# A change to a kernel

A Trainium2 kernel in raw Bass. Each change is traced through the code before it is run; then its result is given, and at the end why.

## The inputs

From the reference program:

~~~python
D_MODEL = 1024
BATCH = 1
SEQ = 256
DEPTH = 2
GRID_W = 64
CTX_LEN = 256
N_MIXERS = 3
Q_BLOCK = 128
ROPE_THETA = 10000.0
NORM_EPS = 1e-6
N_MOD = 6
MLA_HEADS = 8
MLA_Q_LORA = 512
MLA_KV_LORA = 256
MLA_NOPE = 128
MLA_ROPE = 64
MLA_V = 128
CONV_WIDTH = 3
CONV_DIM = D_MODEL
GQA_HEADS = 16
GQA_KV_HEADS = 8
GQA_HEAD_DIM = 128
MOE_GROUPS = 4
MOE_EXPERTS_PER_GROUP = 8
MOE_EXPERTS = MOE_GROUPS * MOE_EXPERTS_PER_GROUP
MOE_TOP_K = 2
MOE_FF = 512
MOE_BLOCK = 128
N_A_LAYERS = DEPTH // 2
N_B_LAYERS = DEPTH - N_A_LAYERS
RMS_EPS = 1e-6
GATED_NORM_EPS = 1e-5
SSM_EXPAND = 2
SSM_D_INNER = SSM_EXPAND * D_MODEL
SSM_HEAD_DIM = 64
SSM_N_HEADS = SSM_D_INNER // SSM_HEAD_DIM
SSM_N_GROUPS = 8
SSM_D_STATE = 128
SSM_CONV = 4
SSM_CHUNK = 128
SSM_CONV_DIM = SSM_D_INNER + 2 * SSM_N_GROUPS * SSM_D_STATE
SSM_IN_DIM = SSM_D_INNER + SSM_CONV_DIM + SSM_N_HEADS
ATT_PATTERNS = ((128, 1), (512, 4), (2048, 16))
ATT_N_GROUPS = len(ATT_PATTERNS)
ATT_HEAD_DIM = 128
def setup_inputs(seed=0):
    out = dict(first_inputs(seed))
    for name, value in second_inputs(seed + 1).items():
        if name != "x":
            out[name + "_2"] = value
    return out
def setup_inputs(seed=0):
    import zlib
    import numpy as np
    out = dict(_drawn_inputs(seed))
    spreads = {}
    factors = {'mla_g_q': 8.0,
     'mla_g_kv': 5.9,
     'a_norm_2': 3.796,
     'ssm_conv_b_2': 4.102,
     'ssm_d_2': 53.328,
     'ssm_norm_2': 5.718,
     'kv_norm_2': 8.0,
     'b_norm_2': 8.0,
     'ffn_norm_2': 5.367}
    for name, (base, spread) in spreads.items():
        noise = np.random.default_rng([zlib.crc32(name.encode()), seed]).standard_normal(out[name].shape)
        drawn = base * np.exp(spread * noise) if base else spread * noise
        out[name] = __import__('jax').numpy.asarray(drawn.astype(out[name].dtype))
    for name, factor in factors.items():
        out[name] = (out[name] * factor).astype(out[name].dtype)
    return out
~~~

## The kernel

This version passes the check below. Parts that the changes do not touch are left out, as marked.

~~~python
import itertools
from contextlib import ExitStack
import numpy as np
import concourse.bass as bass
from concourse import mybir
from concourse.alu_op_type import AluOpType as ALU
F32 = mybir.dt.float32
F32R = mybir.dt.float32r
I32 = mybir.dt.int32
U32 = mybir.dt.uint32
ACT = mybir.ActivationFunctionType
AX = mybir.AxisListType
P = 128
# ... lines 14 to 18 left out
KD = D // P
# ... lines 20 to 23 left out
MLA_HEADS = 8
# ... lines 25 to 31 left out
GROUPS = 4
PER_GROUP = 8
ROUTES = 1 + GROUPS
EXPERTS = GROUPS * PER_GROUP
FF = 512
KF = FF // P
# ... lines 38 to 49 left out
ATT_HEADS = 8
# ... lines 51 to 67 left out
    at, out = 0, {}
# ... lines 69 to 75 left out
    at, out = 0, {}
# ... lines 77 to 80 left out
MATS = ["ident", "ones_1024", "ones_512", "ones_256", "ones", "before", "upto"]
# ... lines 82 to 86 left out
    def up(self, *key):
        self.n += self.step
        if key:
            self.mark(*key)
        return self.sem, self.step
    def mark(self, *key):
        assert self.known or key not in self.values, key
        assert not self.known or self.values[key] == self.n, key
        self.values[key] = self.n
    def at(self, *key):
        return self.sem, self.values[key] if self.known else 1
# ... lines 98 to 104 left out
    def wait_ge(self, sem, value):
        if value > self.passed.get(sem, 0):
            self.passed[sem] = value
            self.engine.wait_ge(sem, value)
# ... lines 109 to 117 left out
class Arena:
    def __init__(self, tensor, size, rounded):
        self.tensor, self.size, self.at, self.rounded = tensor, size, 0, rounded
    def take_twins(self, *shape):
        at = self.at
        plain = self.take(*shape)
        self.at = at
        return plain, self.take(*shape, tensor=self.rounded)
    def take_rounded(self, *shape):
        return self.take(*shape, tensor=self.rounded)
    def take(self, *shape, tensor=None):
        n = int(np.prod(shape))
        view = shaped((tensor or self.tensor)[:, self.at:self.at + n], shape)
        self.at += n
        assert self.at <= self.size, (self.at, self.size)
        return view
# ... lines 134 to 145 left out
        self.psum, self.first, self.table = psum, first, {}
        self.restart()
    def restart(self):
        self.turn, self.held, self.emptied = 0, set(), [self.first] * len(self.psum)
# ... lines 150 to 153 left out
        (before, name), self.emptied[b], self.table[key] = self.emptied[b], (signal, key), b
# ... lines 155 to 159 left out
    def of(self, *key):
        return self.psum[self.table[key]]
# ... lines 162 to 164 left out
        self.slots, self.rounded = zip(*[k.twins(f"ring_{i}", [P, SLOT]) for i in range(RING)])
# ... lines 166 to 183 left out
class Chunk:
# ... lines 185 to 211 left out
    def round_scalar(self, e, w):
# ... lines 213 to 215 left out
        e.activation(ring.rounded[(self.number + 1) % RING][:, 0:n].bitcast(F32R), ring.slots[self.number % RING][:, 0:n],
                     ACT.Copy).then_inc(*self.k.act.up("high", self.name))
# ... lines 218 to 223 left out
    def round_piece_scalar(self, e, w, q):
# ... lines 225 to 227 left out
        e.activation(ring.rounded[(self.number + 1) % RING][:, cols].bitcast(F32R), ring.slots[self.number % RING][:, cols],
                     ACT.Copy).then_inc(*self.k.act.up("high", self.name, q))
# ... lines 230 to 244 left out
        self.first = name[-1] * n_k
# ... lines 246 to 257 left out
class Modulation:
    def __init__(self, k, layer, first, steps, row):
        self.k, self.layer, self.first, self.end, self.row = k, layer, first, first + steps, row
# ... lines 261 to 265 left out
    def step_tensor(self, e, w, at, turn=True):
        k, chunk = self.k, self.chunks[at]
        bank, emptied = k.banks.next(k.act, "mod row", self.layer, at)
# ... lines 269 to 280 left out
        bank, emptied = k.banks.next(k.dve, "mod part", self.layer, at)
# ... lines 282 to 288 left out
    def step_scalar(self, e, w, at):
# ... lines 290 to 293 left out
        bank = k.banks.of("mod row", self.layer, at)
        e.activation(self.row(at), bank[:, :], ACT.Copy).then_inc(*k.act.up("mod row", self.layer, at))
# ... lines 296 to 314 left out
class Squares:
# ... lines 316 to 320 left out
    def square_scalar(self, e, w, n, value, ready):
        k = self.k
        w.wait_ge(*ready)
        if n >= len(self.buffers):
            w.wait_ge(*k.pe.at("sum", self.name, n - len(self.buffers)))
        self.square(e, n, value).then_inc(*k.act.up("square", self.name, n))
    def open_tensor(self, e, w):
        k = self.k
        _, emptied = k.banks.next(k.act, "root", self.name)
        k.banks.hold("root", self.name)
        w.wait_ge(*emptied)
    def sum(self, e, n, final):
        buf = self.buffers[n % len(self.buffers)]
        return e.matmul(self.k.banks.of("root", self.name)[:, 0:self.T], self.k.mat(f"ones_{D}"), buf, start=n == 0, stop=final)
    def tile_tensor(self, e, w, n, final):
        k = self.k
        w.wait_ge(*k.act.at("square", self.name, n))
        self.sum(e, n, final).then_inc(*k.pe.up("sum", self.name, n))
# ... lines 339 to 343 left out
class PooledSquares(Squares):
# ... lines 345 to 348 left out
    def square_scalar(self, e, w, n, value, ready):
        k = self.k
        if n == 0:
            e.activation(k.root_of_one[:, self.number:self.number + 1], k.mat("ones")[:, 0:1], ACT.Sqrt).then_inc(*k.act.up())
# ... lines 353 to 364 left out
    def tile_tensor(self, e, w, n, final):
        k = self.k
        if final:
            bank = k.banks.of("root", self.name)[:, 0:self.T]
            w.wait_ge(*k.pool.at("added", self.name, n - 1))
            e.matmul(bank, k.mat(f"ones_{D}"), self.total, start=True, stop=False)
            w.wait_ge(*k.act.at("square", self.name, n))
            e.matmul(bank, k.mat(f"ones_{D}"), self.buffers[n % 2], start=False, stop=True
                     ).then_inc(*k.pe.up("sums", self.name))
            k.banks.drop("root", self.name)
class Kernel:
    def __init__(self, nc, ctx, a):
# ... lines 377 to 380 left out
        self.constants = self.counted("constants_landed", 16)
        self.psum = [ctx.enter_context(nc.psum_tensor(f"bank_{i}", [P, BANK], F32)) for i in range(8)]
        self.banks = Banks(self.psum, (self.constants, ("constants",)))
        self.ring = Ring(self)
# ... lines 385 to 391 stand in the diff
        self.mod = self.sb("mod", [P, 2, N_MOD * KD, 2])
        self.gain = self.sb("gain", [P, 2, 2, KD, 2])
        self.silu_cond = self.sb("silu_cond", [P, KD, 32])
        self.root_of_one, self.n_pooled = self.sb("root_of_one", [P, 8]), 0
        self.twice = self.sb("twice", [P, 2, KD])
        self.arena_size = 17488
        self.arena_tensor, self.arena_rounded = self.twins("arena", [P, self.arena_size])
    def counted(self, name, step=1):
        self.signals.append(Signal(self.ctx.enter_context(self.nc.semaphore(name)), step))
        return self.signals[-1]
    def sb(self, name, shape, dt=F32):
        return self.ctx.enter_context(self.nc.sbuf_tensor(name, shape, dt))
    def twins(self, name, shape):
        at = -(-self.nc.sbuf_base // 32) * 32
        plain = self.sb(name, shape)
        return plain, self.nc.alloc_sbuf_tensor_at(name + "_rounded", shape, F32, offset=at)
# ... lines 408 to 410 left out
        at, shape = self.layout[name]
        return shaped(self.cols[:, at:at + int(np.prod(shape))], shape)
    def row(self, name):
# ... lines 414 to 420 stand in the diff
        w.wait_ge(*self.dve.at("end", name))
        w.wait_ge(*self.pool.at("end", name))
# ... lines 423 to 427 left out
    def product(self, e, out, lhs, rhs, n_k):
        for k in range(n_k):
# ... lines 430 to 436 stand in the diff
            w.wait_ge(*ready[a])
            for k in range(n_k):
# ... lines 439 to 443 left out
            ends.append(end)
        return ends
    def linear3_tensor(self, e, w, chunk, tag, first, n, values, n_k, T, empties, tiles=None, after=None):
# ... lines 447 to 488 left out
        bank, emptied = self.banks.next(self.act, "root", name)
# ... lines 490 to 518 left out
    def norm_parts_scalar(self, e, w, tag, value, high, chunk=None):
        for k in range(KD):
            w.wait_ge(*self.dve.at(tag, "value", k))
            e.activation(high(k).bitcast(F32R), value(k), ACT.Copy).then_inc(*self.act.up(tag, "high", k))
# ... lines 523 to 526 left out
    def modulated_parts_vector(self, e, w, tag, layer, T, high, low, chunk=None):
# ... lines 528 to 534 left out
        for k in range(KD):
            for c, cols in halves:
                e.scalar_tensor_tensor(self.A[:, k, cols], self.X[:, k, cols], self.gain[:, layer, 0, k, c:c + 1],
# ... lines 538 to 552 left out
    def gated_vector(self, e, w, tag, m, T, layer, j):
        out = self.banks.of(tag, m)
        w.wait_ge(*self.pe.at(tag, m))
        for c in range(T // SEQ):
            cols = slice(c * SEQ, (c + 1) * SEQ)
            end = e.scalar_tensor_tensor(self.X[:, m, cols], out[:, cols], self.mod[:, layer, j * KD + m, c:c + 1],
                                         self.X[:, m, cols], ALU.mult, ALU.add)
            end.then_inc(*self.dve.up())
        self.dve.mark(tag, m)
    def plain_vector(self, e, w, tag, m):
        w.wait_ge(*self.pe.at(tag, m))
        e.tensor_tensor(self.X[:, m, 0:SEQ], self.banks.of(tag, m)[:, 0:SEQ], self.X[:, m, 0:SEQ], ALU.add
                        ).then_inc(*self.dve.up(tag, m))
class Start:
    def __init__(self, k):
        self.k = k
    def sync(self, e, w):
        k, a = self.k, self.k.a
        e.dma_start(k.X[:, :, 0:SEQ], a["xT"].rearrange("(k p) t -> p k t", p=P)).then_inc(*k.constants.up())
        e.dma_start(k.X[:, :, SEQ:SEQ + CTX], a["ctxT"].rearrange("(k p) t -> p k t", p=P)).then_inc(*k.constants.up())
# ... lines 573 to 581 stand in the diff
        w.wait_ge(*self.k.constants.at("constants"))
        w.wait_ge(*self.k.act.at("silu cond"))
    def vector(self, e, w):
        w.wait_ge(*self.k.constants.at("constants"))
    def gpsimd(self, e, w):
        k = self.k
        e.memset(k.silu_cond[:, :, :], 0.0).then_inc(*k.pool.up("cond zero"))
        w.wait_ge(*k.constants.at("constants"))
def k_flat(view):
    return view.rearrange("p a b -> p (a b)")
class Mla:
    def __init__(self, k):
        self.k, a, T = k, k.a, SEQ + CTX
        self.T, self.tables = T, k.counted("tables_landed", 16)
        ar = k.arena()
        self.CQ = ar.take(4, SEQ)
        ar.at = 0
        self.S = [[ar.take(BANK) for _ in range(2)] for _ in range(2)]
        self.CKV, self.KPE = ar.take(2, T), ar.take(2, T)
        (self.QN, self.O_high), self.QR = ar.take_twins(MLA_HEADS, SEQ), ar.take(MLA_HEADS // 2, SEQ)
        self.squared = ar.take(2, T)
        self.V, V_rounded = ar.take_twins(4, MLA_HEADS * P)
# ... lines 604 to 614 left out
        self.first = Modulation(k, 0, 0, 4, lambda at: early[at % 2])
# ... lines 616 to 648 left out
        for at in range(4):
# ... lines 650 to 652 left out
        for at in (4, 5):
            self.rest.fetch(e, w, at)
        self.w_ukv.fetch(e, w)
        for at in range(6, 10):
# ... lines 657 to 659 left out
        for at in range(1, 6):
            self.next_layer.fetch(e, w, at)
        self.k.ring.skip()
        for at in range(6, 10):
# ... lines 664 to 670 left out
        pe, act, dve, banks = k.pe, k.act, k.dve, k.banks
        k.mean_tensor(e, w, "mla in", k.A, KD, T, D)
        for at in range(4):
# ... lines 674 to 798 left out
    def scalar(self, e, w):
        k, T = self.k, self.T
        pe, act, dve, banks = k.pe, k.act, k.dve, k.banks
        for at, n, view in ((0, SEQ, self.cos), (SEQ, SEQ, self.sin), (2 * SEQ, P, self.rot)):
            e.dma_start(view, k.a["tables"][:, at:at + n]).then_inc(*self.tables.up())
        self.tables.mark("tables")
        for i in range(KD):
            e.activation(k.A[:, i, 0:T], k.X[:, i, 0:T], ACT.Square).then_inc(*act.up("square", "mla in", i))
        k.root_scalar(e, w, "mla in", T)
        for at in range(4):
# ... lines 809 to 832 left out
        e.activation(self.raw, banks.of("ckv", 2)[:, :], ACT.Copy).then_inc(*act.up("ckv", 2))
        scale = float(MLA_NOPE + MLA_ROPE) ** -0.5
        def query(c, t):
            dst = self.QN[:, 4 * c + t, :] if t < 4 else self.QR[:, 2 * c + t - 4, :]
            w.wait_ge(*pe.at("uq", c, t))
            e.activation(dst, banks.of("uq", c, t)[:, 0:SEQ], ACT.Copy, scale=scale).then_inc(*act.up("uq", c, t))
# ... lines 839 to 881 left out
    def vector(self, e, w):
        k, T = self.k, self.T
        pe, act, dve, pool, banks = k.pe, k.act, k.dve, k.pool, k.banks
        k.root_vector(e, w, "mla in", T)
        for at in range(4):
# ... lines 887 to 938 left out
        w.wait_ge(*pool.at("kpe zero"))
# ... lines 940 to 972 left out
        last = MLA_HEADS - 1
# ... lines 974 to 976 left out
        for h in range(MLA_HEADS):
            if h == last:
# ... lines 979 to 989 left out
        for modulation, at in self.reduced_at[MLA_HEADS]:
            modulation.step_vector(e, w, at)
        self.next_layer.close_vector(e, w)
        values(last - 1)
        values(last)
# ... lines 995 to 999 left out
    def gpsimd(self, e, w):
        e.memset(self.KPE, 0.0).then_inc(*self.k.pool.up("kpe zero"))
        self.squares.add_gpsimd(e, w)
        self.k.pool.mark("end", "mla")
class Moe:
    def __init__(self, k, layer, T, cap, before):
        self.k, self.layer, self.T, self.cap, self.before, a = k, layer, T, cap, before, k.a
        self.NT = NT = T // P
# ... lines 1008 to 1011 left out
            ("matmul", 1), ("scalar", 1), ("vector", 1), ("gpsimd", 1), ("landed", 16))}
        self.flag = k.sb(f"flag_{layer}", [P, 1])
# ... lines 1014 to 1021 stand in the diff
        n_log = GROUPS + EXPERTS
        self.W = k.X[:, :, SEQ + layer * n_log:SEQ + (layer + 1) * n_log]
        mod_rows = [ar.take(512), ar.take(512)]
        self.last_steps = Modulation(k, layer, 10, 2, lambda at: mod_rows[at % 2])
        of_routes = lambda view: view.rearrange("p t (g e) -> p t g e", g=ROUTES)
# ... lines 1027 to 1033 stand in the diff
        self.back = [ar.take(T) for _ in range(2)]
        self.xt = [ar.take(KD, TEAM * cap) for _ in range(2)]
        self.h, self.ht = [ar.take(FF) for _ in range(2)], [ar.take(KF, cap) for _ in range(2)]
        self.y = [ar.take(BANK) for _ in range(2)]
        self.squares = Squares(k, ("moe", layer), SEQ, [ar.take(SEQ) for _ in range(KD)], k.twice[:, 0, :] if layer else None)
        self.gate, self.up = (a[n][layer].rearrange("x (h p j) n -> x p h j n", h=2, p=P) for n in ("moe_w_gate", "moe_w_up"))
        self.down = a["moe_w_down"][layer].rearrange("x (p k) n -> x p k n", p=P)
        self.gates, self.ups, self.downs = [], [], []
        for x in range(EXPERTS):
            for name, view, to in (("gate", self.gate, self.gates), ("up", self.up, self.ups)):
                to.append([Half(k, (name, layer, x, n), KD // 2, view[x][:, n, :, :]) for n in range(2)])
            self.downs.append([Half(k, ("down", layer, x, n), KF // 2, self.down[x][:, n * KF // 2:(n + 1) * KF // 2, :])
                               for n in range(2)])
        self.key = ("moe", layer)
    def sync(self, e, w):
        for at in (10, 11):
# ... lines 1050 to 1068 left out
        at = x % TEAM * self.cap
        return self.xt[x // TEAM % 2][:, :, at:at + self.cap]
    def acc(self, kk):
        return self.k.banks.of(self.key, "acc", kk // 2)[:, kk % 2 * SEQ:(kk % 2 + 1) * SEQ]
    def gather_tensor(self, e, out, tile, hot, mine):
        feats = slice(tile * P, (tile + 1) * P)
        for t in range(self.NT):
            for f in (self.f_high, self.f_low):
                end = e.matmul(out, f[:, t, feats].bitcast(F32R), mine[:, t, hot].bitcast(F32R),
                               start=t == 0 and f is self.f_high, stop=t == self.NT - 1 and f is self.f_low)
        return end
    def back_tensor(self, e, bank, x):
        for t in range(self.NT):
            end = self.k.turn(e, bank[:, t * P:(t + 1) * P], self.share[x][:, t, :])
        return end
    def turn_h_tensor(self, e, bank, x):
        cap = self.cap
        rows = self.h[x][0:cap, :].rearrange("r (p k) -> r k p", k=KF)
        for i in range(KF):
            end = self.k.turn(e, bank[:, i * cap:(i + 1) * cap], rows[:, i, :], cap)
        return end
    def gate_up_tensor(self, e, bank, xt, n, gate, up):
        cap, ends = self.cap, [None, None]
        for j in range(KD // 2):
            for i, (weights, rows) in enumerate(((gate, slice(cap, 2 * cap)), (up, slice(0, cap)))):
                ends[i] = e.matmul(bank[rows, :], xt[:, n * KD // 2 + j, :], weights[:, j, :],
                                   start=n == 0 and j == 0, stop=n == 1 and j == KD // 2 - 1)
        return ends
    def down_tensor(self, e, bank, x, tiles, weights):
        cap = self.cap
        for i, k in enumerate(tiles):
            for n in range(2):
# ... lines 1101 to 1116 stand in the diff
        pe, act, dve, pool, banks = k.pe, k.act, k.dve, k.pool, k.banks
        for at in (10, 11):
# ... lines 1119 to 1121 left out
        bank, emptied = banks.next(dve, key, "logits")
        w.wait_ge(*emptied)
        w.wait_ge(*self.router.at("router"))
        for t in range(NT):
# ... lines 1126 to 1130 left out
        for t in range(NT):
# ... lines 1132 to 1137 left out
        self.last_steps.turn_tensor(e, w, 10)
        self.last_steps.close_tensor(e, w)
# ... lines 1140 to 1160 stand in the diff
            w.wait_ge(*emptied)
            w.wait_ge(*dve.at(key, "f low"))
# ... lines 1163 to 1187 left out
        def down(x):
# ... lines 1189 to 1191 left out
            for half in self.downs[x]:
                w.wait_ge(*half.landed())
                tiles = range(half.first, half.first + half.n_k)
# ... lines 1195 to 1203 stand in the diff
            gate_up(x)
            if x == 0:
# ... lines 1206 to 1215 left out
        self.squares.open_tensor(e, w)
# ... lines 1217 to 1220 left out
        for b in range(KD // 2):
            banks.drop(key, "acc", b)
        pe.mark("end", key)
    def scalar(self, e, w):
        k, layer, T, NT, cap, key = self.k, self.layer, self.T, self.NT, self.cap, self.key
        pe, act, dve, banks = k.pe, k.act, k.dve, k.banks
# ... lines 1227 to 1232 left out
        for at in (10, 11):
# ... lines 1234 to 1236 left out
        for t in range(NT):
# ... lines 1238 to 1253 left out
        def result(x):
            w.wait_ge(*pe.at(key, "y", x))
            if x >= 2:
                w.wait_ge(*pe.at(key, "sum", x - 2))
            e.activation(self.y[x % 2], banks.of(key, "y", x)[:, :], ACT.Copy).then_inc(*act.up(key, "y", x))
# ... lines 1259 to 1266 left out
        else:
            e.activation(k.root_of_one[:, 7:8], k.mat("ones")[:, 0:1], ACT.Sqrt).then_inc(*act.up())
# ... lines 1269 to 1276 left out
    def vector(self, e, w):
        k, layer, T, NT, cap, key = self.k, self.layer, self.T, self.NT, self.cap, self.key
        pe, act, dve, banks = k.pe, k.act, k.dve, k.banks
# ... lines 1280 to 1291 left out
        for n in range(2):
            e.tensor_scalar(self.slots[:, n * cap:(n + 1) * cap], count[:, 0:cap], 1.0, None, ALU.add).then_inc(*dve.up())
# ... lines 1294 to 1301 left out
        logits = banks.of(key, "logits")[:, 0:NT * n_log].rearrange("p (t n) -> p t n", n=n_log)
# ... lines 1303 to 1305 left out
        def tt(out, x, y, op, *name):
            w.wait_ge(*dve.now())
            e.tensor_tensor(out, x, y, op).then_inc(*dve.up(*name))
        def reduced(out, x, op=ALU.add):
            w.wait_ge(*dve.now())
            e.tensor_reduce(out, x, AX.X, op).then_inc(*dve.up())
# ... lines 1312 to 1314 left out
        def lower(t, half):
# ... lines 1316 to 1318 left out
            dve.mark(key, "f low") if (t, half) == (NT - 1, 1) else None
        def first_max(out):
            reduced(top, score, ALU.max)
            tt(eq, score, along(top, PER_GROUP), ALU.is_equal)
            tt(eq, eq, across(across(k.row("first_8"), ROUTES), NT), ALU.mult)
            reduced(top, eq, ALU.max)
            tt(out, eq, along(top, PER_GROUP), ALU.is_equal)
        reduced(top, prob, ALU.max)
        tt(prob, prob, along(top, PER_GROUP), ALU.subtract, key, "shifted")
# ... lines 1328 to 1330 left out
        tt(prob, prob, along(total, PER_GROUP), ALU.mult)
        tt(score, prob, across(self.bias, NT), ALU.add)
# ... lines 1333 to 1335 left out
        first_max(hot[1])
        in_group = along(hot[0][:, :, 0, 0:GROUPS], PER_GROUP)
# ... lines 1338 to 1344 stand in the diff
                tt(eq, prob, hot[j], ALU.mult)
                reduced(self.weight[j], eq)
        def shared():
            tt(total, self.weight[0], self.weight[1], ALU.add)
            inverse(total)
            tt(total, total, self.weight[0][:, :, 0:1].broadcast_to([P, NT, ROUTES]), ALU.mult)
            for j in range(2):
                tt(self.weight[j], self.weight[j], total, ALU.mult)
        def tables():
            for j, out in enumerate((self.tmp, by_token[:, 1])):
                tt(out.rearrange("p t (g e) -> p t g e", g=GROUPS), chosen[j], along(self.weight[j][:, :, 1:], PER_GROUP), ALU.mult)
            tt(by_token[:, 1], by_token[:, 1], self.tmp, ALU.add)
        lower(0, 0)
        lower(0, 1)
# ... lines 1359 to 1367 stand in the diff
            for t in range(NT):
                e.tensor_tensor(self.mine[team % 2][:, t, :].rearrange("p (x s) -> p x s", x=TEAM).bitcast(F32R),
                                across(self.slots[:, 0:cap], TEAM), along(self.table[:, team * TEAM:(team + 1) * TEAM, 0, t], cap),
                                ALU.is_equal).then_inc(*dve.up(key, "mine", team, t))
            dve.mark(key, "mine", team)
        def shares(x):
            if x >= 2:
                w.wait_ge(*pe.at(key, "back", x - 2))
            for t in range(NT):
                e.scalar_tensor_tensor(self.share[x % 2][:, t, :], self.slots, self.table[:, x, 0, t:t + 1],
                                       self.table[:, x, 1, t:t + 1].broadcast_to([P, P]), ALU.is_equal, ALU.mult
                                       ).then_inc(*dve.up(key, "share", x, t))
            dve.mark(key, "share", x)
        w.wait_ge(*dve.now())
# ... lines 1382 to 1387 stand in the diff
                w.wait_ge(*pe.at(key, "sum", x - 2))
            e.tensor_copy(self.back[x % 2], banks.of(key, "back", x)[:, 0:T]).then_inc(*dve.up(key, "back", x))
# ... lines 1390 to 1399 left out
        for at in (10, 11):
            self.last_steps.step_vector(e, w, at)
        for part, between in enumerate((weights, shared, tables, lambda: self.last_steps.close_vector(e, w))):
            turned_x(0, part)
            between()
        w.wait_ge(*dve.now())
        shares(0)
        reduced(self.most, self.loads, ALU.max)
        w.wait_ge(*dve.now())
        e.tensor_scalar(self.most, self.most, -float(cap), 0.0, ALU.add, ALU.max).then_inc(*dve.up())
        w.wait_ge(*dve.now())
        e.tensor_copy(self.flag[:, :].bitcast(I32), self.most).then_inc(*dve.up(key, "flag"))
# ... lines 1412 to 1424 left out
        w.wait_ge(*pe.at(key, "sum", EXPERTS - 1))
        for m in range(KD):
            self.out_vector(e, m).then_inc(*dve.up(key, "out", m))
            if m % 2:
                dve.mark(key, "acc", m // 2)
# ... lines 1430 to 1433 left out
    def out_vector(self, e, m):
        k, at = self.k, self.k.X[:, m, 0:self.T]
# ... lines 1436 to 1442 stand in the diff
    def more_begin(self, e):
        e.wait_ge(*self.k.dve.at(self.key, "out", KD - 1))
# ... lines 1445 to 1449 left out
    def more_banks(self):
        held = [self.k.banks.table[(self.key, "acc", b)] for b in range(KD // 2)]
        return [self.k.psum[b] for b in range(8) if b not in held]
    def more_views(self):
        slots = self.k.ring.slots
        return [slots[0], slots[1], slots[2]]
# ... lines 1456 to 1472 left out
    def more_tensor(self, e):
        if isinstance(e, Count):
            return
        matmul, (rows, turned, x_turned, spare) = self.more["matmul"].sem, self.more_banks()
        gate, up, down = (view.rearrange("p (k n) -> p k n", k=n) for view, n in zip(self.more_views(), (KD, KD, KF)))
        def awake():
            e.matmul(spare[:, 0:2], self.k.mat("ident"), self.k.mat("ident")[:, 0:2], start=True, stop=True)
        with e.If(self.more_flag(e) > 0):
            self.more_begin(e)
            for n in range(self.n_blocks - 1):
                with e.Fori(0, EXPERTS, 1) as x:
# ... lines 1484 to 1494 left out
                    for half in range(2):
                        tiles = slice(half * KD // 2, (half + 1) * KD // 2)
                        end = self.gate_up_tensor(e, rows, self.rows_of(0), half, gate[:, tiles, :], up[:, tiles, :])[1]
# ... lines 1498 to 1501 left out
                    e.wait_ge(*self.more_count("scalar", it, 2))
                    awake()
# ... lines 1504 to 1511 stand in the diff
            awake()
            for m in range(KD):
                end = self.squares.sum(e, m, m == KD - 1)
            end.then_inc(matmul, 1)
    def more_scalar(self, e):
        if isinstance(e, Count):
            return
        scalar, cap, (rows, turned, x_turned, _) = self.more["scalar"].sem, self.cap, self.more_banks()
        with e.If(self.more_flag(e) > 0):
            self.more_begin(e)
            for n in range(self.n_blocks - 1):
                with e.Fori(0, EXPERTS, 1) as x:
                    it = x + n * EXPERTS
                    e.wait_ge(*self.more_count("matmul", it, 2))
                    e.activation(self.h[0][0:cap, :], rows[cap:2 * cap, :], ACT.Silu).then_inc(scalar, 1)
                    e.wait_ge(*self.more_count("matmul", it, 3))
                    e.activation(k_flat(self.ht[0]), turned[:, 0:KF * cap], ACT.Copy).then_inc(scalar, 1)
                    e.wait_ge(*self.more_count("matmul", it, 4))
                    e.activation(self.y[0], x_turned[:, :], ACT.Copy).then_inc(scalar, 1)
                    e.wait_ge(*self.more_count("vector", it, 6))
            for m in range(KD):
                self.squares.square(e, m, self.k.X[:, m, 0:self.T]).then_inc(scalar, 1)
            e.wait_ge(*self.more_count("matmul", (self.n_blocks - 1) * EXPERTS, 1))
    def more_vector(self, e):
        if isinstance(e, Count):
            return
        vector, cap, (rows, turned, x_turned, _) = self.more["vector"].sem, self.cap, self.more_banks()
        with e.If(self.more_flag(e) > 0):
            self.more_begin(e)
            for n in range(self.n_blocks - 1):
                first = float((n + 1) * cap)
                with e.Fori(0, EXPERTS, 1) as x:
                    it = x + n * EXPERTS
                    e.wait_ge(*self.more_count("gpsimd", it, 1))
                    for t in range(self.NT):
                        e.tensor_scalar(self.mine[0][:, t, 0:cap].bitcast(F32R), self.slots[:, 0:cap], first,
# ... lines 1548 to 1561 left out
                    e.tensor_tensor(h, h, rows[0:cap, :], ALU.mult).then_inc(vector, 1)
# ... lines 1563 to 1579 left out
class Conv:
    def __init__(self, k, before):
        self.k, self.before, a = k, before, k.a
        ar = k.arena()
# ... lines 1584 to 1598 left out
        act, dve, banks = k.act, k.dve, k.banks
# ... lines 1600 to 1603 left out
        for chunk, (part, first) in zip(self.w_in[1:], self.tiles[1:]):
# ... lines 1605 to 1615 left out
    def scalar(self, e, w):
        k, T = self.k, SEQ
        pe, act, dve, banks, taps = k.pe, k.act, k.dve, k.banks, k.col("conv_w")
# ... lines 1619 to 1622 left out
        def halve(m):
            w.wait_ge(*dve.at(("conv", 0), m))
            e.activation(self.Z_high[:, m, :].bitcast(F32R), self.Z[:, m, :], ACT.Copy).then_inc(*act.up("z high", m))
        for n, (part, first) in enumerate(self.tiles):
            (self.w_in + self.w_out)[n + 1].round_scalar(e, w)
            for m in range(first, first + 4):
                if part == 1:
                    w.wait_ge(*pe.at(("conv", 1), m))
                    e.activation(self.C[:, m, :], banks.of(("conv", 1), m)[:, 0:T], ACT.Copy).then_inc(*act.up(("conv", 1), m))
# ... lines 1632 to 1646 left out
        pe, act, dve, pool, banks, taps = k.pe, k.act, k.dve, k.pool, k.banks, k.col("conv_w")
# ... lines 1648 to 1655 left out
        for n, (part, first) in enumerate(self.tiles):
# ... lines 1657 to 1688 left out
class Ssm:
    def __init__(self, k, before):
        self.k, self.before, a = k, before, k.a
        self.NC = NC = SEQ // CHUNK
        self.steps = SSM_G * NC
        ar = k.arena()
        (self.Z, self.Z_low), (self.XBC, self.XBC_rounded) = ar.take_twins(NC, D_INNER), ar.take_twins(32, SEQ)
        self.pad = SSM_CONV - 1
        self.PB, self.acc = ar.take(4, SEQ + self.pad), ar.take(4, SEQ)
# ... lines 1698 to 1741 left out
        bank, emptied = k.banks.next(k.act, "ssm dt heads")
# ... lines 1743 to 1748 left out
        bank, emptied = k.banks.next(k.dve, "ssm dt")
# ... lines 1750 to 1754 left out
    def sums_tensor(self, e, w):
        k = self.k
        bank, emptied = k.banks.next(k.dve, "ssm sums")
# ... lines 1758 to 1761 left out
        e.matmul(bank[:, P:P + HEADS], k.mat("ones"), self.adt[:, 0, :], start=True, stop=True).then_inc(*k.pe.up("ssm sums"))
# ... lines 1763 to 1780 left out
    def scores_tensor(self, e, w, s):
# ... lines 1782 to 1784 left out
        bank, emptied = k.banks.next(k.act, "cb", s)
# ... lines 1786 to 1789 left out
        bank, emptied = k.banks.next(k.dve, "decay", s)
        w.wait_ge(*emptied)
        w.wait_ge(*k.pool.at("ramp", s))
        e.matmul(bank[:, :], k.mat("ones"), self.R[s % 2], start=True, stop=True).then_inc(*k.pe.up("decay", s))
    def z_tensor(self, e, w, s):
        k, pe, banks = self.k, self.k.pe, self.k.banks
# ... lines 1796 to 1801 left out
        bank, parts, values = banks.of("ssm z", n, c), (chunk.high()[0], chunk.low()[0]), self.by_tokens(c)
# ... lines 1803 to 1817 left out
        k, pe, banks = self.k, self.k.pe, self.k.banks
        grp, c = divmod(s, self.NC)
        bank, emptied = banks.next(k.dve, "diag", s)
# ... lines 1821 to 1929 left out
    def scalar(self, e, w):
        k, NC, T = self.k, self.NC, SEQ
        pe, act, dve, pool, banks = k.pe, k.act, k.dve, k.pool, k.banks
# ... lines 1933 to 1939 left out
        e.activation(self.w_dt_high.bitcast(F32R), self.w_dt, ACT.Copy).then_inc(*act.up("ssm dt high"))
# ... lines 1941 to 1984 left out
        for q in range(2):
            w.wait_ge(*pe.at("bt", q))
            e.activation(self.BT[:, q * 512:(q + 1) * 512], banks.of("bt", q)[:, :], ACT.Copy).then_inc(*act.up("bt", q))
        def scores(s):
# ... lines 1989 to 1991 left out
            e.activation(self.CB[s % 2], banks.of("cb", s)[:, 0:P], ACT.Copy).then_inc(*act.up("cb", s))
# ... lines 1993 to 2019 left out
        for s in range(self.steps):
# ... lines 2021 to 2027 left out
            if c == 0:
# ... lines 2029 to 2031 left out
                e.activation(self.PREV, banks.of("state", grp)[:, 0:256], ACT.Copy).then_inc(*act.up("state", grp))
# ... lines 2033 to 2060 left out
    def vector(self, e, w):
        k, NC, T = self.k, self.NC, SEQ
        pe, act, dve, pool, banks = k.pe, k.act, k.dve, k.pool, k.banks
# ... lines 2064 to 2077 left out
        def tt(out, x, y, op, *name):
            w.wait_ge(*dve.now())
            e.tensor_tensor(out, x, y, op).then_inc(*dve.up(*name))
# ... lines 2081 to 2259 left out
class Ffn:
    def __init__(self, k, layer, before):
        self.k, self.layer, self.before, self.key, a = k, layer, before, ("ffn", layer), k.a
        ar = k.arena()
        self.pad = FFN_CONV - 1
        (self.H, self.H_low), self.H_high = ar.take_twins(KFF, SEQ), ar.take_rounded(KFF, SEQ)
        self.PB, self.acc = ar.take(4, 2, SEQ + self.pad), ar.take(4, 2, SEQ)
# ... lines 2267 to 2283 left out
        k, T, key = self.k, SEQ, self.key
        pe, act, dve, pool, banks = k.pe, k.act, k.dve, k.pool, k.banks
        k.meet(w, self.before)
        first = self.w_up[0]
# ... lines 2288 to 2312 left out
        for n, (chunk, (first, n_k)) in enumerate(zip(self.w_down, self.down)):
# ... lines 2314 to 2332 left out
    def scalar(self, e, w):
        k, T, key = self.k, SEQ, self.key
        pe, act, dve, pool, banks = k.pe, k.act, k.dve, k.pool, k.banks
        k.meet(w, self.before)
        k.norm_parts_scalar(e, w, key, lambda i: k.A[:, i, 0:T], self.x_parts[0])
        def make_h(m):
            s = m % 4
            w.wait_ge(*dve.at(key, "taps", m))
            e.activation(self.acc[:, s, 0, :], self.acc[:, s, 0, :], ACT.Silu).then_inc(*act.up(key, "silu", m))
            w.wait_ge(*pool.at(key, "h", m))
            e.activation(self.H_high[:, m, :].bitcast(F32R), self.H[:, m, :], ACT.Copy).then_inc(*act.up(key, "h high", m))
        w.wait_ge(*pool.at(key, "pads"))
        for m in range(KFF):
# ... lines 2346 to 2360 left out
            else:
                w.wait_ge(*pe.at(key, "up", m))
                e.activation(self.PB[:, s, :, self.pad:], banks.of(key, "up", m)[:, :].rearrange("p (j t) -> p j t", j=2),
                             ACT.Copy).then_inc(*act.up(key, "up", m))
# ... lines 2365 to 2377 left out
        k, T, key = self.k, SEQ, self.key
        pe, act, dve, pool, banks = k.pe, k.act, k.dve, k.pool, k.banks
# ... lines 2380 to 2411 left out
    def gpsimd(self, e, w):
        k, key = self.k, self.key
# ... lines 2414 to 2416 left out
        for m in range(KFF):
            s = m % 4
            w.wait_ge(*act.at(key, "silu", m))
            e.tensor_tensor(self.H[:, m, :], self.acc[:, s, 0, :], self.acc[:, s, 1, :], ALU.mult).then_inc(*pool.up(key, "h", m))
# ... lines 2421 to 2425 left out
class Dilated:
    def __init__(self, k, before):
        self.k, self.before, a, T = k, before, k.a, SEQ
        self.tables = k.counted("rotary_landed", 16)
        ar = k.arena()
# ... lines 2431 to 2438 left out
        plain, rounded = (x.rearrange("p k t -> p (k t)") for x in (k.A, k.A_rounded))
# ... lines 2440 to 2482 left out
    def tensor(self, e, w):
        k, T = self.k, SEQ
        pe, act, dve, banks = k.pe, k.act, k.dve, k.banks
# ... lines 2486 to 2619 left out
        last = ATT_HEADS - 1
# ... lines 2621 to 2639 left out
        pe, act, dve, banks = k.pe, k.act, k.dve, k.banks
# ... lines 2641 to 2696 left out
    def vector(self, e, w):
        k, T, R = self.k, SEQ, ROPE_DIM
        pe, act, dve, banks = k.pe, k.act, k.dve, k.banks
# ... lines 2700 to 2714 left out
        def tops(h, q):
# ... lines 2716 to 2724 left out
            e.tensor_reduce(self.small[:, 0, q:q + 1], self.S[q], AX.X, ALU.max, negate=True).then_inc(*dve.up("att top", h, q))
# ... lines 2726 to 2758 left out
        last = ATT_HEADS - 1
# ... lines 2760 to 2781 left out
        self.k, self.before = k, before
# ... lines 2783 to 2852 left out
def _constants():
    f = np.float32
    i = np.arange(P)
    mats = np.stack([np.eye(P, dtype=f), np.full((P, P), 1 / 1024, f), np.full((P, P), 1 / 512, f),
# ... lines 2857 to 2884 left out
def _vectors(v):
# ... lines 2886 to 2897 left out
    rows = {"first_4": np.arange(GROUPS, 0, -1, dtype=f), "first_8": np.arange(PER_GROUP, 0, -1, dtype=f),
# ... lines 2899 to 2922 left out
~~~

## The check

Each version is built for the chip and then run in the instruction-level simulator with its race detector on. The run must end, and the outputs must be finite and agree with the reference within bounds. A version can fail by a data race, a semaphore race, a deadlock, NaN or inf, wrong values, a read of memory that it has not written, or a refusal by the build. The simulator fills memory that was never written with NaN and refuses most reads of bytes that still belong to an earlier tile. The race detector takes semaphore waits and drains, with what follows from them, as order. Queue order serves between TensorE's matmuls and transposes, except in the row-tile case below; on another engine it does not order a compute instruction's write after an earlier compute instruction's read, whatever the distance. It also counts as data races, when nothing orders them, two engines on one PSUM bank and 32-partition quadrant, reads included; two matmuls from different row tiles of one tiling mode into one bank and quadrant; and two Pool instructions in which different Q7 cores both read or both write the same 16 partitions, the cores being counted from each operand's start partition. A wait on an engine's compute instruction covers its earlier compute instructions. Most reads of SBUF or PSUM bytes last written under another tensor's name are refused, padding included.

## Change 1, to the kernel above

~~~diff
--- before.py
+++ after.py
@@ -385,7 +385,7 @@
         self.layout, ncol = column_layout()
         self.row_at, nrow = row_layout()
         self.cols, self.rows = self.sb("cols", [P, ncol]), self.sb("rows", [P, nrow])
-        self.mats = self.sb("mats", [P, len(MATS), P])
+        self.mats_plain, self.mats_rounded = self.twins("mats", [P, len(MATS), P])
         self.X = self.sb("residual", [P, KD, SEQ + CTX])
         self.A, self.A_rounded = self.twins("normed", [P, KD, SEQ + CTX])
         self.rstd = self.sb("rstd", [P, SEQ + CTX])
@@ -414,7 +414,9 @@
         at, n = self.row_at[name]
         return self.rows[:, at:at + n]
     def mat(self, name):
-        return self.mats[:, MATS.index(name), :]
+        return self.mats_rounded[:, MATS.index(name), :]
+    def mat_rounded(self, name):
+        return self.mats_rounded[:, MATS.index(name), :].bitcast(F32R)
     def meet(self, w, name):
         w.wait_ge(*self.pe.at("end", name))
         w.wait_ge(*self.act.at("end", name))
@@ -430,7 +432,7 @@
             end = e.matmul(out, lhs(k), rhs(k), start=k == 0, stop=k == n_k - 1)
         return end
     def turn(self, e, out, in_, rows=P):
-        return e.transpose(out, in_, self.mats[0:rows, 0, 0:rows])
+        return e.transpose(out, in_, self.mats_rounded[0:rows, 0, 0:rows])
     def product3(self, e, w, out, weights, values, n_k, ready, tiles=None, weights_move=False, start=True, stop=True):
         ends = []
         for n, (a, b) in enumerate(((0, 0), (0, 1), (1, 0))):
@@ -573,9 +575,10 @@
     def scalar(self, e, w):
         k, a = self.k, self.k.a
         e.dma_start(k.cols[:, :], a["cols"]).then_inc(*k.constants.up())
-        e.dma_start(k.mats[:, :, :], a["mats"]).then_inc(*k.constants.up())
+        e.dma_start(k.mats_plain[:, :, :], a["mats"]).then_inc(*k.constants.up())
         e.dma_start(k.rows[:, :], a["rows"].broadcast_to([P, a["rows"].shape[1]])).then_inc(*k.constants.up("constants"))
         w.wait_ge(*k.constants.at("constants"))
+        e.activation(k.mats_rounded[:, :, :].bitcast(F32R), k.mats_plain[:, :, :], ACT.Copy).then_inc(*k.act.up("mats rounded"))
         w.wait_ge(*k.pool.at("cond zero"))
         e.activation(k.silu_cond[:, :, 0:2], k.col("cond"), ACT.Silu).then_inc(*k.act.up("silu cond"))
     def tensor(self, e, w):
@@ -1014,8 +1017,7 @@
         ar = k.arena()
         self.table = ar.take(EXPERTS, 2, NT)
         self.column = ar.take(2, NT)
-        self.slots, self.zero = ar.take(P), ar.take(P)
-        self.zeros_by = k.mats[:, 0:4, :].rearrange("p m n -> p (m n)")
+        self.slots = ar.take(P)
         self.f_high, self.f_low = ar.take_rounded(NT, D), ar.take_rounded(NT, D)
         self.weight = [ar.take(NT, ROUTES) for _ in range(2)]
         self.chosen = ar.take(2, NT * EXPERTS)
@@ -1027,7 +1029,7 @@
         self.prob, self.score, self.eq, *self.hot = (of_routes(ar.take(NT, ROUTES * PER_GROUP)) for _ in range(5))
         self.top, self.total = ar.take(NT, ROUTES), ar.take(NT, ROUTES)
         self.bias = ar.take(ROUTES, PER_GROUP)
-        self.both, self.tmp = ar.take(NT, EXPERTS), ar.take(NT, EXPERTS)
+        self.both_rounded, self.tmp = ar.take_rounded(NT, EXPERTS), ar.take(NT, EXPERTS)
         self.loads, self.most = ar.take(EXPERTS), ar.take(1)
         self.mine = [ar.take_rounded(NT, TEAM * cap) for _ in range(2)]
         self.share = [ar.take(NT, P) for _ in range(2)]
@@ -1101,16 +1103,13 @@
                 end = e.matmul(bank[n * cap:(n + 1) * cap, :], self.ht[x][:, k, :], weights[:, i, n * 512:(n + 1) * 512],
                                start=k == 0, stop=k == KF - 1)
         return end
-    def open_tensor(self, e):
-        for b in range(KD // 2):
-            e.matmul(self.k.banks.of(self.key, "acc", b)[:, :], self.zero, self.zeros_by, start=True, stop=False)
-    def sum_tensor(self, e, x, last):
+    def sum_tensor(self, e, x, first, last):
         cap = self.cap
         for i in range(KD // 2):
             for n in range(2):
                 kk, rows = n * KD // 2 + i, slice(n * cap, (n + 1) * cap)
                 end = e.matmul(self.acc(kk), self.y[x][rows, i * P:(i + 1) * P], self.back[x][rows, :],
-                               start=False, stop=last and kk % 2 == 1)
+                               start=first and kk % 2 == 0, stop=last and kk % 2 == 1)
         return end
     def tensor(self, e, w):
         k, layer, T, NT, key = self.k, self.layer, self.T, self.NT, self.key
@@ -1140,21 +1139,16 @@
         bank, emptied = banks.next(dve, key, "ranks")
         w.wait_ge(*emptied)
         w.wait_ge(*dve.at(key, "both"))
-        for t in range(NT):
-            out = bank[:, t * EXPERTS:(t + 1) * EXPERTS]
-            for s in range(t):
-                e.matmul(out, k.mat("ones"), self.both[:, s, :], start=s == 0, stop=False)
-            e.matmul(out, k.mat("before"), self.both[:, t, :], start=t == 0, stop=True)
-        out = bank[:, NT * EXPERTS:(NT + 1) * EXPERTS]
-        for t in range(NT):
-            end = e.matmul(out, k.mat("ones"), self.both[:, t, :], start=t == 0, stop=t == NT - 1)
-        end.then_inc(*pe.up(key, "ranks"))
-        w.wait_ge(*pool.at(key, "zero"))
+        both, n = self.both_rounded.bitcast(F32R), NT * EXPERTS
+        e.matmul(bank[:, 0:n], k.mat_rounded("before"), both.rearrange("p t x -> p (t x)"), start=True, stop=False)
+        e.matmul(bank[:, EXPERTS:n], k.mat_rounded("ones"), both[:, 0, :], start=False, stop=False)
+        e.matmul(bank[:, n:2 * n], k.mat_rounded("ones"), both.rearrange("p t x -> p (t x)"), start=False, stop=True
+                 ).then_inc(*pe.up(key, "ranks"))
+        acc_emptied = []
         for b in range(KD // 2):
             _, emptied = banks.next(dve, key, "acc", b)
             banks.hold(key, "acc", b)
-            w.wait_ge(*emptied)
-        self.open_tensor(e)
+            acc_emptied.append(emptied)
         def gather(team, part):
             cap = self.cap
             bank, emptied = banks.next(dve, key, "xt", team, part)
@@ -1195,9 +1189,12 @@
                 self.down_tensor(e, bank, x % 2, tiles, half.view()).then_inc(*pe.up("half free", half.number))
             pe.mark(key, "y", x)
         def add(x):
+            if x == 0:
+                for emptied in acc_emptied:
+                    w.wait_ge(*emptied)
             w.wait_ge(*act.at(key, "y", x))
             w.wait_ge(*dve.at(key, "back", x))
-            self.sum_tensor(e, x % 2, x == EXPERTS - 1).then_inc(*pe.up(key, "sum", x))
+            self.sum_tensor(e, x % 2, x == 0, x == EXPERTS - 1).then_inc(*pe.up(key, "sum", x))
         for part in range(KD // 2):
             gather(0, part)
         for x in range(EXPERTS):
@@ -1338,7 +1335,8 @@
         chosen = [self.chosen[:, j, :].rearrange("p (t g e) -> p t g e", t=NT, g=GROUPS) for j in range(2)]
         for j in range(2):
             tt(chosen[j], hot[j][:, :, 1:, :], in_group, ALU.mult)
-        tt(self.both.rearrange("p t e -> p (t e)"), self.chosen[:, 0, :], self.chosen[:, 1, :], ALU.add, key, "both")
+        tt(self.both_rounded.rearrange("p t e -> p (t e)").bitcast(F32R), self.chosen[:, 0, :], self.chosen[:, 1, :], ALU.add,
+           key, "both")
         by_token = self.table.rearrange("p x w t -> p w t x")
         def weights():
             for j in range(2):
@@ -1359,9 +1357,8 @@
         bank = banks.of(key, "ranks")
         w.wait_ge(*pe.at(key, "ranks"))
         w.wait_ge(*dve.now())
-        e.scalar_tensor_tensor(by_token[:, 0], bank[:, 0:NT * EXPERTS].rearrange("p (t x) -> p t x", t=NT), 1.0, self.both,
+        e.scalar_tensor_tensor(by_token[:, 0], bank[:, 0:NT * EXPERTS].rearrange("p (t x) -> p t x", t=NT), 1.0, self.both_rounded,
                                ALU.add, ALU.mult).then_inc(*dve.up())
-        e.tensor_copy(self.loads, bank[:, NT * EXPERTS:(NT + 1) * EXPERTS]).then_inc(*dve.up(key, "ranks"))
         def places_of(team):
             if team >= 2:
                 w.wait_ge(*pe.at(key, "xt", team - 2, KD // 2 - 1))
@@ -1382,6 +1379,8 @@
         places_of(0)
         lower(1, 0)
         lower(1, 1)
+        e.tensor_reduce(self.loads, bank[:, NT * EXPERTS:2 * NT * EXPERTS].rearrange("p (t x) -> p x t", t=NT), AX.X, ALU.add
+                        ).then_inc(*dve.up(key, "ranks"))
         def turned_back(x):
             w.wait_ge(*pe.at(key, "back", x))
             if x >= 2:
@@ -1436,7 +1435,6 @@
         return e.scalar_tensor_tensor(at, self.acc(m), k.mod[:, self.layer, 5 * KD + m, 0:1], at, ALU.mult, ALU.add)
     def gpsimd(self, e, w):
         self.k.meet(w, self.before)
-        e.memset(self.zero, 0.0).then_inc(*self.k.pool.up(self.key, "zero"))
         w.wait_ge(*self.k.dve.at(self.key, "flag"))
         self.more_gpsimd(e)
         self.k.pool.mark("end", self.key)
@@ -1504,8 +1502,7 @@
                     self.down_tensor(e, x_turned, 0, range(KF), down).then_inc(matmul, 1)
                     e.wait_ge(*self.more_count("scalar", it, 3))
                     awake()
-                    self.open_tensor(e)
-                    self.sum_tensor(e, 0, True).then_inc(matmul, 1)
+                    self.sum_tensor(e, 0, True, True).then_inc(matmul, 1)
                     e.wait_ge(*self.more_count("vector", it, 6))
                     awake()
             e.wait_ge(*self.more_count("scalar", (self.n_blocks - 1) * EXPERTS, KD))
~~~

### Trace

1. The hunks, in order.
 - `mats` becomes twins `mats_plain`/`mats_rounded`, [P, 7, 128], on the same bytes.
 - `mat` reads the rounded twin and `mat_rounded` gives an F32R view; `turn` takes its identity from the rounded twin.
 - `Start.scalar` loads the plain twin by DMA, then ACT copies plain to rounded and raises `act` under "mats rounded".
 - `Moe` loses `zero` and `zeros_by`; `both` becomes `both_rounded`.
 - `open_tensor` goes; `sum_tensor` takes `first` and starts even `kk` itself.
 - The ranks matmuls become three F32R ones over columns 0:2n; the `pool` "zero" wait goes; the acc bank waits move into `add(0)`.
 - DVE writes `both_rounded` as F32R, reads it as F32, and fills `loads` by a `tensor_reduce` placed after `lower(1, 1)`, which now carries "ranks".
 - The Pool memset goes, and the overflow path calls `sum_tensor(e, 0, True, True)`.

2. Twins: who writes `mats_rounded` before each read? The DMA writes `mats_plain`; ACT waits on `constants.at("constants")`, reads plain and writes rounded in place in one instruction, element by element. Plain is read only there, under the name that wrote it. Later reads use the rounded name. `twins` rounds `sbuf_base` up to 32, as it does for "normed" and "arena". The second name takes no further space.

3. Does PE wait for the rounding? `Start.tensor` has `w.wait_ge(*self.k.act.at("silu cond"))`. "silu cond" is incremented by the ACT instruction after the rounding, and a wait on an engine's compute instruction covers its earlier compute instructions. PE is ordered by that line.

4. Could another engine read the constants early? `Start.vector` and `Start.gpsimd` wait only for `constants`. The printed ACT reads of `mat` are `k.mat("ones")[:, 0:1]` in the pooled squares and in `Moe`. They come after ACT has waited on PE signals such as `pe.at("uq", c, t)`, and PE had waited for "silu cond", so the chain runs ACT, PE, ACT. DVE and Pool reads of the matrices, if any, are in lines left out; stages after the first begin with `meet`, which waits on `act`.

5. Does rounding alter values? The matrices printed by name are identity, 1/1024, 1/512, 1/256, ones and triangles of 0 and 1. All are powers of two or zero, so a shorter mantissa changes nothing.

6. Ranks, with NT = 2, EXPERTS = 32, n = 64. The first matmul, `start=True`, writes columns 0:64 with before × both for t = 0 and 1. The second adds ones × both[0] to columns 32:64. The third writes 64:128 with `start=False`. By the Trainium skill's PSUM page, `first_mm` clears the bits of the whole 2 KiB bank, so 64:128 has clear bits and is overwritten, while 32:64 has set bits and is added to. All three use 128 rows, so there is no row-tile pair. For t = 0 the old code gave before × both[0]; for t = 1 ones × both[0] + before × both[1]. These are the same sums, and the integers up to 256 are exact.

7. Operands: both sides of these matmuls are F32R. `both_rounded` is written by `tt(... .bitcast(F32R), ...)` and the matrices by an F32R activation, so each producer rounds. Moving widths are 64, 32 and 64, and the output stays in one bank. DVE then reads `both_rounded` as F32 under the same name, with only one PSUM tensor input in that instruction. No printed line reads `self.both` any more.

8. Does stopping only on 64:128 leave 0:64 unfinished? The old accumulators opened a whole bank with `stop=False` and stopped only at odd `kk`, and DVE read the even half. The skill says `last_mm` has no observable effect on hardware. The passing kernel already had a half never stopped, so a bank-wise rule is met here as well.

9. `loads`: bank columns 64:128, viewed "p x t", reduced over t, give [P, 32], the total per expert. `pe.at(key, "ranks")` was waited on earlier by DVE. `reduced(self.most, self.loads, ALU.max)` begins with `dve.now()`, which orders the read after the write. `most` therefore gets finished data. The table written by `scalar_tensor_tensor` is covered by `w.wait_ge(*dve.now())` before `places_of(0)`.

10. Can the later "ranks" increment deadlock? With ranks at bank r and acc on the next four, a plain rotation puts xt parts 0 to 2 on the remaining three banks and part 3 on r, where PE waits for the reduce. DVE reaches the reduce after `places_of(0)` and `lower(1, 1)`. `places_of(0)` has no xt wait for team 0, and gather itself waits for "f low", marked by `lower(1, 1)`. DVE's first wait on xt, `turned_x(0, 0)`, is after the reduce. The order is acyclic. The reduce also covers the earlier DVE read of the same bank, so PE cannot overwrite either.

11. Accumulators: `kk = n*4 + i`. The order is 0, 4, 1, 5, 2, 6, 3, 7, with banks 0, 2, 0, 2, 1, 3, 1, 3. For x = 0, kk 0, 4, 2 and 6 start; each clears its bank. kk 1, 5, 3 and 7 come later into columns 256:512 of the same banks with clear bits, so they overwrite. For x = 1, a middle x and x = 31 there is no start, all bits are set and everything adds. No even half is cleared after its odd half was written.

12. Do row tiles collide in a bank? With cap below 128, n = 0 uses the lower rows and writes only banks 0 and 1; n = 1 uses the upper rows and writes only 2 and 3. No bank receives both, so the row-tile hazard is absent. The removed zeroing matmul used 128 rows.

13. Waits moved: the four acc `emptied` pairs are now waited on in `add(0)`, ahead of the first matmul into those banks. `hold` keeps gather and down off them. Gather still has its own `emptied` wait and "f low". The removed `pool` "zero" wait protected only `zero`, which no printed line uses now. Nothing else depended on it.

14. Pool: it meets, waits for "flag", runs the overflow code and marks "end" at the unchanged count. `mark` asserts only on keys, so an equal value is legal.

15. Overflow path: each trip starts all four banks anew by kk 0, 4, 2, 6 and fills the odd halves by overwrite, which matches zero-then-add. The waits around it, `more_count("scalar", it, 3)` and the vector one, stay.

16. Arena: one 128-column take is dropped, so later views move down by 512 bytes and the total shrinks. `both_rounded` keeps its size.

17. Weighing: no fault emerged. The riskiest new access is the unstarted write of the odd halves and of ranks columns 64:128, closed by `start=first and kk % 2 == 0` and the bank-wide clear. The remaining doubt is in left-out users of `mats` or `both`. The forecast is a pass.

Verdict before the run: it passes the check (chance of passing: 86 in 100).

### Result

The version passed the check. It also gave the right result on a Trainium2 chip.

## Why change 1 passed

A near version read memory that it had not written, or went out of bounds:

~~~text
RuntimeError: Attempt to read data for sbuf tensor mats (id: 20) accessed memory that's potentially conflicting with
  - mats_rounded_55 (line 407, 
~~~

From that version to this one (the hunks that bear on the fault; 3 others are left out):

~~~diff
--- before.py
+++ after.py
@@ -386,5 +386,5 @@
         self.row_at, nrow = row_layout()
         self.cols, self.rows = self.sb("cols", [P, ncol]), self.sb("rows", [P, nrow])
-        self.mats, self.mats_rounded = self.twins("mats", [P, len(MATS), P])
+        self.mats_plain, self.mats_rounded = self.twins("mats", [P, len(MATS), P])
         self.X = self.sb("residual", [P, KD, SEQ + CTX])
         self.A, self.A_rounded = self.twins("normed", [P, KD, SEQ + CTX])
@@ -415,5 +415,5 @@
         return self.rows[:, at:at + n]
     def mat(self, name):
-        return self.mats[:, MATS.index(name), :]
+        return self.mats_rounded[:, MATS.index(name), :]
     def mat_rounded(self, name):
         return self.mats_rounded[:, MATS.index(name), :].bitcast(F32R)
@@ -433,5 +433,5 @@
         return end
     def turn(self, e, out, in_, rows=P):
-        return e.transpose(out, in_, self.mats[0:rows, 0, 0:rows])
+        return e.transpose(out, in_, self.mats_rounded[0:rows, 0, 0:rows])
     def product3(self, e, w, out, weights, values, n_k, ready, tiles=None, weights_move=False, start=True, stop=True):
         ends = []
@@ -576,8 +576,8 @@
         k, a = self.k, self.k.a
         e.dma_start(k.cols[:, :], a["cols"]).then_inc(*k.constants.up())
-        e.dma_start(k.mats[:, :, :], a["mats"]).then_inc(*k.constants.up())
+        e.dma_start(k.mats_plain[:, :, :], a["mats"]).then_inc(*k.constants.up())
         e.dma_start(k.rows[:, :], a["rows"].broadcast_to([P, a["rows"].shape[1]])).then_inc(*k.constants.up("constants"))
         w.wait_ge(*k.constants.at("constants"))
-        e.activation(k.mats_rounded[:, :, :].bitcast(F32R), k.mats[:, :, :], ACT.Copy).then_inc(*k.act.up("mats rounded"))
+        e.activation(k.mats_rounded[:, :, :].bitcast(F32R), k.mats_plain[:, :, :], ACT.Copy).then_inc(*k.act.up("mats rounded"))
         w.wait_ge(*k.pool.at("cond zero"))
         e.activation(k.silu_cond[:, :, 0:2], k.col("cond"), ACT.Silu).then_inc(*k.act.up("silu cond"))
@@ -1030,5 +1030,5 @@
         self.top, self.total = ar.take(NT, ROUTES), ar.take(NT, ROUTES)
         self.bias = ar.take(ROUTES, PER_GROUP)
-        (self.both, self.both_rounded), self.tmp = ar.take_twins(NT, EXPERTS), ar.take(NT, EXPERTS)
+        self.both_rounded, self.tmp = ar.take_rounded(NT, EXPERTS), ar.take(NT, EXPERTS)
         self.loads, self.most = ar.take(EXPERTS), ar.take(1)
         self.mine = [ar.take_rounded(NT, TEAM * cap) for _ in range(2)]
@@ -1358,5 +1358,5 @@
         w.wait_ge(*pe.at(key, "ranks"))
         w.wait_ge(*dve.now())
-        e.scalar_tensor_tensor(by_token[:, 0], bank[:, 0:NT * EXPERTS].rearrange("p (t x) -> p t x", t=NT), 1.0, self.both,
+        e.scalar_tensor_tensor(by_token[:, 0], bank[:, 0:NT * EXPERTS].rearrange("p (t x) -> p t x", t=NT), 1.0, self.both_rounded,
                                ALU.add, ALU.mult).then_inc(*dve.up())
         def places_of(team):
~~~

The change puts two SBUF tensor names on the same bytes. It could most easily break at a read under the name that did not write last. The message shows the checker's rule: a read under `mats` of bytes last written as `mats_rounded` is refused.

In this version the DMA writes `mats_plain`. One ACT instruction, after `constants`, reads that name and writes `mats_rounded`. From there `mat` returns `self.mats_rounded[:, MATS.index(name), :]`, `turn` passes `self.mats_rounded[0:rows, 0, 0:rows]`, and the F32R view comes from the same tensor. PE is ordered behind the rounding by `w.wait_ge(*self.k.act.at("silu cond"))`, a later ACT increment.

The near version had the same activation, but `mat` and `turn` still read `self.mats`. The message names `mats` against `mats_rounded_55`; the refused read is likely one of those two, since it does not name the instruction. The in-place activation has the same form in the passing version. The same repair was made for `both`: DVE writes `both_rounded` and reads `self.both_rounded`.

The dropped zeroing holds because `start=first and kk % 2 == 0` clears each whole bank's bits (PSUM page), so the odd halves overwrite first and add later.

The trace in hindsight. The forecast was right. Step 2 decided it ("Later reads use the rounded name"), with step 3 for the order, and steps 6 and 11 for the PSUM starts, whose columns and bank order recount correctly.

False: step 14, "`mark` asserts only on keys". Its second assert compares `self.values[key] == self.n`; the recorded value must match, and two keys may still share one value. Step 4's "stages after the first begin with `meet`" is also false if `Start` counts as the first: the printed openings of `scalar`, `vector` and `gpsimd` in `Mla` have no `meet`.

Step 4's place for the pooled squares, step 10's "plain rotation" of banks and the triangles in step 5 rest on left-out lines. The result settles for this run the left-out users of `mats` and `both`, and the chip gave the right result too.

To carry over. When a change gives the same SBUF bytes a second, rounded tensor name, check that every read after the rounding, helper functions and transposes included, uses the name that wrote last.
